# A change to a kernel

A Trainium2 kernel in Tile for eight cores. Each change is traced through the code before it is run; then its result is given, and at the end why.

## The reference

~~~python
import jax, jax.numpy as jnp
from jax import lax
import numpy as np
D_MODEL = 2048
BATCH = 1
SEQ = 256
DEPTH = 2
N_A_LAYERS = DEPTH // 2
N_B_LAYERS = DEPTH - N_A_LAYERS
CONV_WIDTH = 31
N_HEADS = 16
HEAD_DIM = D_MODEL // N_HEADS
D_FF = -(-(8 * D_MODEL) // (3 * 256)) * 256
BRANCHES = ((128, 1), (512, 4), (2048, 16))
BLOCK = 128
RMS_EPS = 1e-6
LN_EPS = 1e-5
kernel_name = "yoco_conformer_dilated_alibi"
def _rmsnorm(x, g):
    xf = x.astype(jnp.float32)
    y = xf * lax.rsqrt(jnp.mean(xf * xf, axis=-1, keepdims=True) + RMS_EPS)
    return (y * g.astype(jnp.float32)).astype(x.dtype)
def _layernorm(x, g, b):
    xf = x.astype(jnp.float32)
    mu = jnp.mean(xf, axis=-1, keepdims=True)
    var = jnp.mean(jnp.square(xf - mu), axis=-1, keepdims=True)
    y = (xf - mu) * lax.rsqrt(var + LN_EPS) * g.astype(jnp.float32) + b.astype(jnp.float32)
    return y.astype(x.dtype)
def _swiglu(h, w_gate, w_up, w_down):
    return (jax.nn.silu(h @ w_gate) * (h @ w_up)) @ w_down
def _conformer_conv(h, w1, b1, dw, dw_b, ln_g, ln_b, w2, b2):
    u = h @ w1 + b1
    a, gate = jnp.split(u, 2, axis=-1)
    u = a * jax.nn.sigmoid(gate)
    u = lax.conv_general_dilated(
        u, dw[:, None, :].astype(u.dtype), window_strides=(1,),
        padding=[(CONV_WIDTH - 1, 0)],
        dimension_numbers=("NWC", "WIO", "NWC"),
        feature_group_count=u.shape[-1]) + dw_b
    u = jax.nn.silu(_layernorm(u, ln_g, ln_b))
    return u @ w2 + b2
def _alibi_slopes():
    h = jnp.arange(1, N_HEADS + 1, dtype=jnp.float32)
    return jnp.exp2(-8.0 * h / N_HEADS)
def _residue_major(t, d):
    b, s, h, e = t.shape
    L = s // d
    return t.reshape(b, L, d, h, e).transpose(0, 2, 1, 3, 4), L
def _shared_branch_kv(k, v):
    out = []
    for window, d in BRANCHES:
        n_off = window // d
        kr, L = _residue_major(k, d)
        vr, _ = _residue_major(v, d)
        nb = -(-L // BLOCK)
        pad = ((0, 0), (0, 0), (n_off, nb * BLOCK - L), (0, 0), (0, 0))
        idx = jnp.arange(nb)[:, None] * BLOCK + jnp.arange(BLOCK + n_off)[None, :]
        out.append((jnp.pad(kr, pad)[:, :, idx], jnp.pad(vr, pad)[:, :, idx]))
    return out
def _dilated_attention(q, branch_kv):
    b, s, h, e = q.shape
    slopes = _alibi_slopes()
    scale = HEAD_DIM ** -0.5
    outs, lses = [], []
    for (window, d), (k_win, v_win) in zip(BRANCHES, branch_kv):
        n_off = window // d
        qr, L = _residue_major(q, d)
        nb = -(-L // BLOCK)
        qr = jnp.pad(qr, ((0, 0), (0, 0), (0, nb * BLOCK - L), (0, 0), (0, 0)))
        qr = qr.reshape(b, d, nb, BLOCK, h, e)
        scores = jnp.einsum("brnqhe,brnkhe->brnhqk", qr, k_win,
                            preferred_element_type=jnp.float32) * scale
        qi = jnp.arange(BLOCK)[:, None]
        kk = jnp.arange(BLOCK + n_off)[None, :]
        j = qi - kk + n_off
        key_idx = jnp.arange(nb)[:, None, None] * BLOCK + kk[None] - n_off
        valid = (j >= 0) & (j <= n_off) & (key_idx >= 0)
        bias = -slopes[:, None, None] * (d * j).astype(jnp.float32)
        logits = jnp.where(valid[None, None, :, None], scores + bias[None, None, None], -jnp.inf)
        m = jnp.max(logits, axis=-1, keepdims=True)
        p = jnp.exp(logits - m)
        den = jnp.sum(p, axis=-1, keepdims=True)
        o = jnp.einsum("brnhqk,brnkhe->brnqhe", p / den, v_win.astype(jnp.float32))
        lse = (m + jnp.log(den))[..., 0].transpose(0, 1, 2, 4, 3)
        o = o.reshape(b, d, nb * BLOCK, h, e)[:, :, :L].transpose(0, 2, 1, 3, 4).reshape(b, s, h, e)
        lse = lse.reshape(b, d, nb * BLOCK, h)[:, :, :L].transpose(0, 2, 1, 3).reshape(b, s, h)
        outs.append(o)
        lses.append(lse)
    w = jax.nn.softmax(jnp.stack(lses, axis=0), axis=0)
    return jnp.sum(w[..., None] * jnp.stack(outs, axis=0), axis=0)
def setup_float32(seed: int = 0) -> dict:
    key = jax.random.key(0)
    ks = jax.random.split(key, 24)
    D, F, W = D_MODEL, D_FF, CONV_WIDTH
    def dense(k, shape, fan_in):
        return jax.random.normal(k, shape, jnp.float32) * (fan_in ** -0.5)
    def gain(k, shape):
        return 1.0 + 0.02 * jax.random.normal(k, shape, jnp.float32)
    def bias(k, shape):
        return 0.02 * jax.random.normal(k, shape, jnp.float32)
    return {
        "x": jax.random.normal(ks[0], (BATCH, SEQ, D), jnp.float32),
        "a_norm_g": gain(ks[1], (N_A_LAYERS, D)),
        "conv_w1": dense(ks[2], (N_A_LAYERS, D, 2 * D), D),
        "conv_b1": bias(ks[3], (N_A_LAYERS, 2 * D)),
        "conv_dw": dense(ks[4], (N_A_LAYERS, W, D), W),
        "conv_dw_b": bias(ks[5], (N_A_LAYERS, D)),
        "conv_ln_g": gain(ks[6], (N_A_LAYERS, D)),
        "conv_ln_b": bias(ks[7], (N_A_LAYERS, D)),
        "conv_w2": dense(ks[8], (N_A_LAYERS, D, D), D),
        "conv_b2": bias(ks[9], (N_A_LAYERS, D)),
        "kv_norm_g": gain(ks[10], (D,)),
        "w_k": dense(ks[11], (D, D), D),
        "w_v": dense(ks[12], (D, D), D),
        "b_norm_g": gain(ks[13], (N_B_LAYERS, D)),
        "w_q": dense(ks[14], (N_B_LAYERS, D, D), D),
        "w_o": dense(ks[15], (N_B_LAYERS, D, D), D),
        "ffn_norm_g": gain(ks[16], (DEPTH, D)),
        "ffn_w_gate": dense(ks[17], (DEPTH, D, F), D),
        "ffn_w_up": dense(ks[18], (DEPTH, D, F), D),
        "ffn_w_down": dense(ks[19], (DEPTH, F, D), F),
        "final_norm_g": gain(ks[20], (D,)),
    }
def reference_float32(x, a_norm_g, conv_w1, conv_b1, conv_dw, conv_dw_b, conv_ln_g, conv_ln_b,
              conv_w2, conv_b2, kv_norm_g, w_k, w_v, b_norm_g, w_q, w_o,
              ffn_norm_g, ffn_w_gate, ffn_w_up, ffn_w_down, final_norm_g):
    b, s, _ = x.shape
    h = x
    shared_kv = None
    for layer in range(DEPTH):
        if layer < N_A_LAYERS:
            a = layer
            h = h + _conformer_conv(_rmsnorm(h, a_norm_g[a]), conv_w1[a], conv_b1[a],
                                    conv_dw[a], conv_dw_b[a], conv_ln_g[a], conv_ln_b[a],
                                    conv_w2[a], conv_b2[a])
        else:
            if layer == N_A_LAYERS:
                kv_in = _rmsnorm(h, kv_norm_g)
                k = (kv_in @ w_k).reshape(b, s, N_HEADS, HEAD_DIM)
                v = (kv_in @ w_v).reshape(b, s, N_HEADS, HEAD_DIM)
                shared_kv = _shared_branch_kv(k, v)
            i = layer - N_A_LAYERS
            q = (_rmsnorm(h, b_norm_g[i]) @ w_q[i]).reshape(b, s, N_HEADS, HEAD_DIM)
            att = _dilated_attention(q, shared_kv).astype(h.dtype).reshape(b, s, D_MODEL)
            h = h + att @ w_o[i]
        h = h + _swiglu(_rmsnorm(h, ffn_norm_g[layer]), ffn_w_gate[layer],
                        ffn_w_up[layer], ffn_w_down[layer])
    return _rmsnorm(h, final_norm_g)
_drawn_inputs = setup_float32
def setup_float32(seed=0):
    import zlib
    import numpy as np
    out = dict(_drawn_inputs(seed))
    spreads = {}
    factors = {'a_norm_g': 3.868,
     'conv_b1': 3.753,
     'conv_ln_g': 3.528,
     'conv_ln_b': 4.124,
     'kv_norm_g': 7.289,
     'b_norm_g': 8.0,
     'ffn_norm_g': 3.105,
     'final_norm_g': 2.864}
    for name, (base, spread) in spreads.items():
        noise = np.random.default_rng([zlib.crc32(name.encode()), seed]).standard_normal(out[name].shape)
        drawn = base * np.exp(spread * noise) if base else spread * noise
        out[name] = __import__('jax').numpy.asarray(drawn.astype(out[name].dtype))
    for name, factor in factors.items():
        out[name] = (out[name] * factor).astype(out[name].dtype)
    return out
def setup_inputs():
    return {k: jnp.asarray(v).astype(jnp.bfloat16) for k, v in setup_float32(0).items()}
def reference(**inputs):
    out = reference_float32(**{k: v.astype(jnp.float32) for k, v in inputs.items()})
    return jax.tree.map(lambda v: v.astype(jnp.bfloat16), out)
~~~

## The kernel

This version passes the check below. Parts that the changes do not touch are left out, as marked.

~~~python
import numpy as np
from concourse import mybir
import concourse.bass as bass
BF = mybir.dt.bfloat16
F16 = mybir.dt.float16
F32 = mybir.dt.float32
A = mybir.ActivationFunctionType
OP = mybir.AluOpType
AX = mybir.AxisListType
ET = mybir.EngineType
NC = 8
D = 2048
FF = 704
W = 31
P = 128
CORES = ("core_a", "core_b", "hbm")
def input_shard_spec():
    last3 = (None, None, CORES)
    return {
        "conv_dw": last3,
        "conv_dw_b": (None, CORES),
        "conv_ln_g": (None, CORES),
# ... lines 23 to 38 left out
    mult = ((d <= 128).astype(np.float64) + (d % 4 == 0) + (d % 16 == 0)) * (d >= 0)
# ... lines 40 to 45 left out
def kernel(tc, ins, outs):
    nc = tc.nc
    V, S, T, G, SY = nc.vector, nc.scalar, nc.tensor, nc.gpsimd, nc.sync
# ... lines 49 to 60 left out
    c32_d = nc.inline_tensor(c32, name="c32")
    bt_d = nc.inline_tensor(_bias_table(), name="btab")
    pid = SY.partition_id()
    pidg = G.partition_id()
    pidv = V.partition_id()
    with tc.sbuf_pool(name="sb", bufs=1) as pool, tc.psum_pool(name="ps", bufs=8) as pp:
        def sb(shape, dt, name, tag=None, bufs=None):
            kw = {}
            if tag:
                kw["tag"] = tag
            if bufs:
                kw["bufs"] = bufs
            return pool.tile(shape, dt, name=name, **kw)
        def bank(dt=F32):
            return pp.tile([P, 512] if dt == F32 else [P, 1024], dt, name="bank", tag="bank")
# ... lines 76 to 79 left out
        r2 = per_t([P, NC, 256], F16, "r2")
# ... lines 81 to 83 left out
        r6 = per_t([P, NC, 256], F16, "r6")
        s2 = per_t([P, NC, 1], F32, "s2")
        s4 = per_t([P, NC, 1], F32, "s4")
        s6 = per_t([P, NC, 1], F32, "s6")
        r6b = per_t([P, 256], F16, "r6b")
        r7 = per_t([P, D], F16, "r7")
        r8 = [r3[t][:].rearrange("p r f -> p (r f)").bitcast(BF) for t in range(2)]
        shared = [t_[:] for grp in (r0, r1, r2, r3, r4, r6, s2, s4, s6, r6b, r7) for t_ in grp]
        with tc.collective(replica_groups=[list(range(8))], shared_outs=shared, sems=30) as cc, \
                tc.manual_schedule(engines={ET.PE, ET.DVE, ET.Activation, ET.Pool, ET.SP}):
            sem_i = [0]
            def send(dst, src, **pat):
                s = cc.sems[sem_i[0]]
                sem_i[0] += 1
                inc = cc.remote_dma_broadcast_einops(dst, src, remote_sem=s, **pat)
                cc.wait_inc(s, inc, acquire=[dst])
            wq_hist = []
            hold = [None]
            def after(ins_, other, why):
                tc.add_manual_dep(ins_, other.name,
                                  mybir.DependencyInfo(mybir.DependencyClass.Sync, mybir.DependencyReason.DATA),
                                  reason=why)
            deep = [3]
            def wload(out, in_):
                depth = deep[0]
                ins_ = SY.dma_start(out=out, in_=in_).ins
                if hold[0] is not None:
                    after(ins_, hold[0], "leave the rings to the exchanges")
                    hold[0] = None
                if len(wq_hist) >= depth:
                    after(ins_, wq_hist[-depth], "keep the DMA rings shallow")
                wq_hist.append(ins_)
            warm = sb([P, 1], F32, "warm")
            V.memset(warm[:], 0.0)
            def table(func):
                S.activation(out=warm[:], in_=warm[:], func=func)
            x_sb = [sb([P, D], BF, f"x{t}", tag=f"xs{t}") for t in range(2)]
            k16 = sb([P, 368], F16, "k16")
            VR = [sb([P, P], BF, f"VR{i}") for i in range(3)]
            rows = {}
            pos = [0, 0, 0]
            def vload(eng, name, ap, n, which=0):
                rows[name] = (which, pos[which])
                eng.dma_start(out=VR[which][pos[which]:pos[which] + n, :], in_=ap)
                pos[which] += n
# ... lines 129 to 132 left out
            ident16 = k16[:, 0:128]
            k32 = sb([P, 256], F32, "k32")
            dwb = sb([1, 256], BF, "dwb")
            vload(G, "lng", ins["conv_ln_g"].rearrange("o (c p) -> (o c) p", p=P), 2, 2)
            G.dma_start(out=k32[:], in_=c32_d[:, :])
            vload(G, "b1a", ins["conv_b1"][:, bass.ds(pidg * 256, 256)].rearrange("o (c p) -> (o c) p", p=P), 2, 2)
            vload(G, "b1g", ins["conv_b1"][:, bass.ds(pidg * 256 + D, 256)].rearrange("o (c p) -> (o c) p", p=P), 2, 2)
            vload(G, "lnb", ins["conv_ln_b"].rearrange("o (c p) -> (o c) p", p=P), 2, 2)
            vload(G, "b2", ins["conv_b2"].rearrange("o (c p) -> (o c) p", p=P), 2, 2)
            vload(G, "fg", ins["ffn_norm_g"].rearrange("o (c p) -> (o c) p", p=P), 4, 2)
            vload(G, "bg", ins["b_norm_g"].rearrange("o (k p) -> (o k) p", p=P), 16, 2)
            vload(G, "kvg", ins["kv_norm_g"].rearrange("(k p) -> k p", p=P), 16, 2)
            G.dma_start(out=dwb[:], in_=ins["conv_dw_b"][:, :])
            identf = k32[:, 0:128]
            w1v = ins["conv_w1"][0].rearrange("(k p) f -> p k f", p=P)
            w1 = []
            def load_x(t):
# ... lines 150 to 163 left out
                for d in range(2):
                    wload(w[:, 4 * d:4 * d + 4, :], w2v[:, 8 * c + 4 * d:8 * c + 4 * d + 4, :])
                w2.append(w)
            def load_gu(l, groups=(0, 1, 2)):
                gv = ins["ffn_w_gate"][l].rearrange("(k p) f -> p k f", p=P)
                uv = ins["ffn_w_up"][l].rearrange("(k p) f -> p k f", p=P)
                res = []
                for g in groups:
                    n = 256 if g < 2 else 192
                    halves = []
                    for c in range(2):
                        w = sb([P, 8, 2 * n], BF, f"gu{l}_{g}{c}", tag=f"gu{g}{c}")
                        kk = 4 if g < 2 else 2
                        for d in range(0, 8, kk):
                            for s_, v_ in ((0, gv), (1, uv)):
                                wload(w[:, d:d + kk, s_ * n:s_ * n + n],
                                      v_[:, 8 * c + d:8 * c + d + kk, 256 * g:256 * g + n])
                        halves.append(w)
                    res.append(halves)
                return res
            gu = load_gu(0)
            def load_dn(l):
                w = sb([P, 6, D], BF, f"dn{l}", tag="dn")
                for k in range(6):
                    r_ = k * P if k < 5 else FF - P
                    for hf in range(2):
                        wload(w[:, k, 1024 * hf:1024 * hf + 1024],
                              ins["ffn_w_down"][l, r_:r_ + P, 1024 * hf:1024 * hf + 1024])
                return w
# ... lines 193 to 202 left out
            def small(name, n=1):
                return sb([P, n], F32, name, tag=f"sm_{name}", bufs=2)
            def work(name, dt=F32, n=256, bufs=2):
                return sb([P, n], dt, name, tag=f"wk_{name}", bufs=bufs)
            def rsqrt(dst, src):
                n = src.shape[0]
                G.tensor_tensor(out=dst, in0=src, in1=mhalf[0:n, :], op=OP.pow)
            identb = sb([P, P], BF, "identb")
            V.tensor_copy(identb[:], ident16)
            VT = [None, None, None]
            def vtrans(i):
                n = pos[i]
                vb = bank(BF)
                T.transpose(vb[:, 0:n], VR[i][0:n, :], identb[0:n, 0:n])
                VT[i] = sb([P, n], F32, f"VT{i}")
                V.tensor_copy(VT[i][:], vb[:, 0:n])
# ... lines 219 to 228 left out
            ps1 = [None, None]
            def x_trans(t, part):
                k0, k1, eng = ((0, 8, V), (8, 14, S), (14, 16, V))[part]
                tb = bank(BF)
# ... lines 233 to 239 left out
                else:
                    for k in range(n):
                        S.activation(out=xgT[:, k0 + k, t * P:(t + 1) * P], in_=tb[:, k * P:(k + 1) * P],
                                     func=A.Copy, scale=vec("ag", k0 + k))
            def warm_up(n):
                wz = bank()
                for i in range(n):
                    T.matmul(wz[:, 0:P], lhsT=oneb[:], rhs=oneb[:], start=True, stop=True)
            def x_sq(t):
                for hf in range(2):
                    S.activation(out=r7[t][:, 1024 * hf:1024 * hf + 1024].bitcast(BF), in_=x_sb[t][:, 1024 * hf:1024 * hf + 1024],
                                 func=A.Square, scale=float(D) ** -0.5, accum_out=ssx[t][:, hf:hf + 1])
            def x_ms(t):
                ms = small("ms")
                V.tensor_scalar(out=ms[:], in0=ssx[t][:, 0:1], scalar1=ssx[t][:, 1:2], scalar2=1e-6, op0=OP.add, op1=OP.add)
                dgx[t] = small("rs")
                rsqrt(dgx[t][:], ms[:])
            def x_dg(t):
                dg = work("dg", F32, P)
                V.tensor_scalar(out=dg[:], in0=identf, scalar1=dgx[t][:], scalar2=None, op0=OP.mult)
                dgx[t] = dg
            def x_own(t):
                V.tensor_copy(xo[:, t, :], x_sb[t][:, bass.ds(pidv * 256, 256)])
            def x_rB(t):
                ps = bank()
                T.matmul(ps[:, 0:P], lhsT=onesf[:], rhs=dgx[t][:], start=True, stop=True)
                rB = sb([P, P], F32, "rB", tag="rB", bufs=2)
                S.activation(out=rB[:], in_=ps[:, 0:P], func=A.Copy)
                rBx[t] = rB
            def taps(eng, lst):
                for c, i in lst:
                    if eng is S:
                        S.activation(out=diag[:, c, i, :], in_=identb[:], func=A.Copy, scale=vec("dw", 2 * i + c))
                    else:
                        eng.tensor_scalar(out=diag[:, c, i, :], in0=identb[:], scalar1=vec("dw", 2 * i + c), scalar2=None, op0=OP.mult)
            def w1_mm(t, cs):
                if ps1[t] is None:
                    ps1[t] = bank()
                for ch in cs:
                    for kt in range(4 * ch, 4 * ch + 4):
                        for m in (2, 3, 0, 1):
                            T.matmul(ps1[t][:, m * P:(m + 1) * P], lhsT=w1[ch][:, kt % 4, m * P:(m + 1) * P],
                                     rhs=xgT[:, kt, t * P:(t + 1) * P], start=(kt == 0 and m == 2), stop=(kt == 15),
                                     skip_group_check=True)
# ... lines 284 to 309 left out
            def conv_stats(t):
                pc = cps[t]
                bs = sb([P, 6], F32, "bs", tag="bs", bufs=2)
                V.bn_stats(out=bs[:], in_=pc[:, 0:256])
                mv = small("mv", 2)
                V.bn_aggr(out=mv[:], in_=bs[:])
                V.scalar_tensor_tensor(out=mv[:, 1:2], in0=mv[:, 0:1], scalar=mv[:, 0:1], in1=mv[:, 1:2], op0=OP.mult, op1=OP.add)
                send(r0[t][:], mv[:], repeat="R p f -> S p R f")
# ... lines 318 to 344 left out
            def square(h32):
                sq = work("sq", BF)
                S.activation(out=sq[:], in_=h32, func=A.Square)
                return sq
            def stats(sq, dst):
                pst = bank()
                for c in range(2):
                    T.matmul(pst[:, 0:1], lhsT=sq[:, c * P:(c + 1) * P], rhs=invd[:], start=(c == 0), stop=(c == 1))
                sp = small("sp")
                V.tensor_scalar(out=sp[:], in0=pst[:, 0:1], scalar1=1e-6 / NC, scalar2=None, op0=OP.add)
                send(dst[:], sp[:], repeat="R p f -> S p R f")
# ... lines 356 to 365 left out
            def w2_out(t):
# ... lines 367 to 370 left out
                    V.tensor_scalar(out=h1[:, c * P:(c + 1) * P], in0=ps[:, c * P:(c + 1) * P], scalar1=vec("b2", c),
                                    scalar2=None, op0=OP.add)
# ... lines 373 to 377 left out
                return square(h1[:])
            def rstd_a(s_):
                s = small("st")
                V.tensor_reduce(out=s[:], in_=s_[:].rearrange("p r o -> p o r"), axis=AX.X, op=OP.add)
                rs = small("rs")
                rsqrt(rs[:], s[:])
                return rs
            def rstd_b(rs):
                dg = work("dg", F32, P)
                V.tensor_scalar(out=dg[:], in0=identf, scalar1=rs[:], scalar2=None, op0=OP.mult)
                return dg
            def rstd_bcast(dg):
                ps = bank()
                T.matmul(ps[:, 0:P], lhsT=onesf[:], rhs=dg[:], start=True, stop=True)
                rB = sb([P, P], F32, "rB", tag="rB", bufs=2)
                S.activation(out=rB[:], in_=ps[:, 0:P], func=A.Copy)
                return rB
            def act_rhs(r, kt):
                return r[:, kt // 2, (kt % 2) * P:(kt % 2 + 1) * P]
            act = [None, None]
            last_mm = [None]
            def gu_mm(t, r, wt, gi, regs=None, ps=None):
                if ps is None:
                    ps = bank()
                for reg in regs if regs is not None else range(4 if gi < 2 else 3):
                    for kt in range(16):
                        T.matmul(ps[:, reg * P:(reg + 1) * P], lhsT=wt[gi][kt // 8][:, kt % 8, reg * P:(reg + 1) * P],
                                 rhs=act_rhs(r, kt), start=(kt == 0), stop=(kt == 15))
                return ps
            def gu_ev(t, ps, gi, rB):
                at = act[t]
                rb2 = rB[:].unsqueeze(1).to_broadcast([P, 2, P])
                g = work("g")
                s = work("s")
                u = work("u")
                V.tensor_tensor(out=g[:].rearrange("p (a n) -> p a n", a=2),
                                in0=ps[:, 0:256].rearrange("p (a n) -> p a n", a=2), in1=rb2, op=OP.mult)
                S.activation(out=s[:], in_=g[:], func=A.Tanh, scale=0.5)
                if gi < 2:
                    V.tensor_tensor(out=u[:].rearrange("p (a n) -> p a n", a=2),
                                    in0=ps[:, 256:512].rearrange("p (a n) -> p a n", a=2), in1=rb2, op=OP.mult)
                    V.scalar_tensor_tensor(out=s[:], in0=s[:], scalar=1.0, in1=g[:], op0=OP.add, op1=OP.mult)
                    V.scalar_tensor_tensor(out=at[:, 2 * gi * P:(2 * gi + 2) * P], in0=s[:], scalar=0.5, in1=u[:],
                                           op0=OP.mult, op1=OP.mult)
                else:
                    V.tensor_tensor(out=u[0:64, 0:P], in0=ps[64:128, P:2 * P], in1=rB[64:128, :], op=OP.mult)
                    V.tensor_tensor(out=u[64:128, 0:P], in0=ps[0:64, 2 * P:3 * P], in1=rB[0:64, :], op=OP.mult)
                    V.tensor_tensor(out=u[64:128, P:2 * P], in0=ps[64:128, 2 * P:3 * P], in1=rB[64:128, :], op=OP.mult)
                    V.scalar_tensor_tensor(out=s[64:128, P:2 * P], in0=s[0:64, P:2 * P], scalar=1.0, in1=g[0:64, P:2 * P],
                                           op0=OP.add, op1=OP.mult)
                    V.scalar_tensor_tensor(out=s[:, 0:P], in0=s[:, 0:P], scalar=1.0, in1=g[:, 0:P], op0=OP.add, op1=OP.mult)
                    V.scalar_tensor_tensor(out=at[:, 4 * P:5 * P], in0=s[:, 0:P], scalar=0.5, in1=u[:, 0:P],
                                           op0=OP.mult, op1=OP.mult)
                    V.scalar_tensor_tensor(out=at[64:128, 5 * P:6 * P], in0=s[64:128, P:2 * P], scalar=0.5,
                                           in1=u[64:128, P:2 * P], op0=OP.mult, op1=OP.mult)
            def new_act(t):
                act[t] = sb([P, 6 * P], F16, "act", tag="act", bufs=2)
                G.memset(act[t][0:64, 5 * P:6 * P], 0.0)
            ev = [0]
            def evac(dst, src):
                ev[0] ^= 1
                if ev[0]:
                    V.tensor_copy(dst, src)
                else:
                    S.activation(out=dst, in_=src, func=A.Copy)
            dsrc = [None, None]
            def dn0(t, w, bs=(0, 1, 2, 3)):
                if bs[0] == 0:
                    dsrc[t] = sb([P, 16 * P], F16, f"s3_{t}", tag=f"xs{t}")
                src = dsrc[t]
                for b in bs:
                    ps = bank()
                    for kts in ((0, 1, 2, 3), (4, 5)):
                        for j in range(4):
                            ct = 4 * b + j
                            for kt in kts:
                                T.matmul(ps[:, j * P:(j + 1) * P], lhsT=w[:, kt, ct * P:(ct + 1) * P],
                                         rhs=act[t][:, kt * P:(kt + 1) * P], start=(kt == 0 and j == 0), stop=(kt == 5),
                                         skip_group_check=True)
                    evac(src[:, b * 512:(b + 1) * 512], ps[:])
                if bs[-1] == 3:
                    send(r3[t][:], src[:].rearrange("p (s f) -> p s f", s=8), rearrange="R p S f -> S p R f")
            def reduce0(t):
                ps = bank()
                for R in range(8):
# ... lines 463 to 471 left out
            def load_qkv():
# ... lines 473 to 482 left out
                wqkv.extend(res[i] for i in range(6))
            def fold_qkv(i, ks):
                w = wqkv[i]
                nm = "bg" if i < 2 else "kvg"
# ... lines 487 to 495 left out
            def qk_mm(t, a):
                ps = bank()
                for c in range(2):
                    for kt in range(16):
                        w = wqkv[2 * a + kt // 8]
                        T.matmul(ps[:, c * P:(c + 1) * P], lhsT=w[:, kt % 8, c * P:(c + 1) * P].bitcast(F16),
                                 rhs=act_rhs(r4[t], kt), start=(kt == 0), stop=(kt == 15))
                return ps
            def qk_ev(t, a, ps, rB):
                dst = (qT, kT)[a]
                V.tensor_tensor(out=dst[:, :, t * P:(t + 1) * P], in0=ps[:, 0:256].rearrange("p (a n) -> p a n", a=2),
                                in1=rB[:].unsqueeze(1).to_broadcast([P, 2, P]), op=OP.mult)
            vps = [None, None]
            def v_mm(t, kts):
                if vps[t] is None:
                    vps[t] = bank()
                for kt in kts:
                    T.matmul(vps[t][:, 0:256], lhsT=act_rhs(r4[t], kt), rhs=wqkv[4 + kt // 8][:, kt % 8, :].bitcast(F16),
                             start=(kt == 0), stop=(kt == 15))
            def v_ev(t, rs):
                V.tensor_scalar(out=vv_[t][:], in0=vps[t][:, 0:256], scalar1=rs[:], scalar2=None, op0=OP.mult)
            def scores(t):
# ... lines 518 to 567 left out
            def wo_mm(t, w, cs):
                if wops[t] is None:
                    wops[t] = bank()
                ps = wops[t]
                for c in cs:
                    for kt in range(16):
                        T.matmul(ps[:, c * P:(c + 1) * P], lhsT=w[:, kt, c * P:(c + 1) * P], rhs=act_rhs(r5[t], kt),
                                 start=(kt == 0), stop=(kt == 15))
            def wo_out(t):
# ... lines 577 to 586 left out
                return square(h3[:]), h3h
            def tok_res(t, h3h):
                tb = bank(F16)
                for c in range(2):
                    T.transpose(tb[:, c * P:(c + 1) * P], h3h[:, c * P:(c + 1) * P], ident16)
                h3t = work("h3t", F16)
                V.tensor_copy(h3t[:], tb[:, 0:256])
                send(r6b[t][:], h3t[:], rearrange="R (S t) c -> S (R t) c")
            def dn1(t, w, bs=(0, 1, 2, 3)):
                if bs[0] == 0:
                    dsrc[t] = sb([P, D], F16, f"s7_{t}", tag=f"xs{t}")
                src = dsrc[t]
                for b in bs:
                    ps = bank()
                    for kt in range(6):
                        T.matmul(ps[:], lhsT=act[t][:, kt * P:(kt + 1) * P], rhs=w[:, kt, b * 512:(b + 1) * 512],
                                 start=(kt == 0), stop=(kt == 5))
                    evac(src[:, b * 512:(b + 1) * 512], ps[:])
                    if t == 1 and b in (1, 3):
                        h_ = slice(512 * (b - 1), 512 * (b + 1))
                        send(r7[t][:, h_], src[:, h_], rearrange="R (S t) c -> S (R t) c")
                if t == 0 and bs[-1] == 3:
                    send(r7[t][:], src[:], rearrange="R (S t) c -> S (R t) c")
            fps = [None, None]
            frs = [None, None]
            def final_b(t, js):
                if js[0] == 0:
                    fps[t] = bank()
# ... lines 615 to 639 left out
            def store(t):
                for c0, c1 in ((0, 2048),) if t == 0 else ((0, 1024), (1024, 2048)):
                    SY.dma_start(out=out[0, t * P:(t + 1) * P, c0:c1], in_=r8[t][:, c0:c1])
# ... lines 643 to 648 left out
            x_trans(0, 1)
            x_trans(0, 2)
            x_sq(0)
            taps(V, tl[:16])
            taps(G, tl[36:42])
            w1_mm(0, [0])
            x_ms(0)
            taps(G, tl[42:48])
            vtrans(2)
            b1gh = sb([P, 2], F32, "b1gh")
            V.tensor_scalar(out=b1gh[:], in0=vec("b1g", 0, 2), scalar1=0.5, scalar2=None, op0=OP.mult)
            taps(V, tl[16:20])
            w1_mm(0, [1])
            x_dg(0)
            w1_mm(0, [2])
            x_rB(0)
            taps(S, tl[27:36])
            taps(V, tl[20:27])
            w1_mm(0, [3])
            glu(0)
            x_trans(1, 1)
            taps(V, tl[48:])
            x_trans(1, 0)
            x_trans(1, 2)
            x_sq(1)
            x_ms(1)
            conv_mm(0)
            conv_stats(0)
            w1_mm(1, [0, 1, 2, 3])
            x_dg(1)
            x_rB(1)
            ln_a(0)
# ... lines 681 to 685 left out
            w2_mm(0, [0, 1])
            q0_ = w2_out(0)
            conv_mm(1, [1])
            conv_stats(1)
            stats(q0_, s2[0])
            new_act(0)
            p0 = gu_mm(0, r2[0], gu, 0)
            dn = load_dn(0)
            load_qkv()
            wo = load_wo()
            rs = rstd_a(s2[0])
            ln_a(1)
            ln_b(1)
            table(A.Exp)
            dg = rstd_b(rs)
            rB = rstd_bcast(dg)
            gu_ev(0, p0, 0, rB)
            btab = sb([P, 2, 256], F32, "btab_sb")
            G.dma_start(out=btab[:].rearrange("p h k -> p (h k)"), in_=bt_d[bass.ds(pidg * P, P), :])
            p1 = gu_mm(0, r2[0], gu, 1)
            gu_ev(0, p1, 1, rB)
            w2_mm(1, [0, 1])
            q1_ = w2_out(1)
            p2 = gu_mm(0, r2[0], gu, 2)
            stats(q1_, s2[1])
            gu_ev(0, p2, 2, rB)
            new_act(1)
            dn0(0, dn)
            rs = rstd_a(s2[1])
            gF = sb([P, 256], BF, "gF")
            for j in range(8):
                G.dma_start(out=gF[16 * j:16 * j + 16, :],
                            in_=ins["final_norm_g"][256 * j:256 * j + 256].partition_broadcast(16))
            fold_qkv(2, range(8))
            fold_qkv(3, range(8))
            dg = rstd_b(rs)
            p0 = gu_mm(1, r2[1], gu, 0)
            rB1 = rstd_bcast(dg)
            rq = reduce0(0)
            gu_ev(1, p0, 0, rB1)
            fold_qkv(0, range(8))
            fold_qkv(1, range(8))
            p1 = gu_mm(1, r2[1], gu, 1)
            stats(rq, s4[0])
            gu_ev(1, p1, 1, rB1)
            rs0 = rstd_a(s4[0])
            dg = rstd_b(rs0)
            pk = qk_mm(0, 1)
# ... lines 734 to 736 left out
            qk_ev(0, 0, pq, rB)
            fold_qkv(4, range(8))
            fold_qkv(5, range(8))
            p2 = gu_mm(1, r2[1], gu, 2, [0])
            pn = scores(0)
            v_mm(0, range(16))
            v_ev(0, rs0)
            gu_mm(1, r2[1], gu, 2, [1], p2)
            pv_t(0, pn)
            gu_mm(1, r2[1], gu, 2, [2], p2)
            pv(0)
            gu_ev(1, p2, 2, rB1)
            gu = load_gu(1)
            dn0(1, dn, [0, 1])
            wo_mm(0, wo, [0, 1])
            q0_, hr0 = wo_out(0)
            dn0(1, dn, [2])
            stats(q0_, s6[0])
            tok_res(0, hr0)
            dn0(1, dn, [3])
            dn = load_dn(1)
            new_act(0)
            rs = rstd_a(s6[0])
            dg = rstd_b(rs)
            p0 = gu_mm(0, r6[0], gu, 0)
            rB = rstd_bcast(dg)
            rq = reduce0(1)
            gu_ev(0, p0, 0, rB)
            p1 = gu_mm(0, r6[0], gu, 1)
            stats(rq, s4[1])
            gu_ev(0, p1, 1, rB)
            rs1 = rstd_a(s4[1])
            dg = rstd_b(rs1)
            pk = qk_mm(1, 1)
            rB1 = rstd_bcast(dg)
            qk_ev(1, 1, pk, rB1)
            pq = qk_mm(1, 0)
            qk_ev(1, 0, pq, rB1)
            p2 = gu_mm(0, r6[0], gu, 2, [0])
            pn = scores(1)
            v_mm(1, range(16))
            v_ev(1, rs1)
            gu_mm(0, r6[0], gu, 2, [1], p2)
            pv_t(1, pn)
            gu_mm(0, r6[0], gu, 2, [2], p2)
            pv(1)
            gu_ev(0, p2, 2, rB)
            new_act(1)
            dn1(0, dn, [0, 1])
            wo_mm(1, wo, [0, 1])
# ... lines 787 to 790 left out
            dn1(0, dn, [3])
            rs = rstd_a(s6[1])
            dg = rstd_b(rs)
            p0 = gu_mm(1, r6[1], gu, 0)
            rB = rstd_bcast(dg)
            gu_ev(1, p0, 0, rB)
            final_b(0, range(8))
            p1 = gu_mm(1, r6[1], gu, 1)
            gu_ev(1, p1, 1, rB)
            final_c(0)
            store(0)
            p2 = gu_mm(1, r6[1], gu, 2)
            gu_ev(1, p2, 2, rB)
            dn1(1, dn)
            warm_up(30)
            final_b(1, range(8))
            final_c(1)
            store(1)
~~~

## The check

Each version is built for the chip and then run in the instruction-level simulator with its race detector on. The run must end, and the outputs must be finite and agree with the reference within bounds. A version can fail by a data race, a semaphore race, a deadlock, NaN or inf, wrong values, a read of memory that it has not written, or a refusal by the build. The simulator fills memory that was never written with NaN and refuses most reads of bytes that still belong to an earlier tile. Tile gives a tile its slot at its first write; tiles of one tag take their slots in the order in which the code first writes them, while other ready work may be reordered; a deadlock over slots is found when the kernel is built. The race detector takes semaphore waits and drains, with what follows from them, as order. Queue order serves between TensorE's matmuls and transposes, except in the row-tile case below; on another engine it does not order a compute instruction's write after an earlier compute instruction's read, whatever the distance. It also counts as data races, when nothing orders them, two engines on one PSUM bank and 32-partition quadrant, reads included; two matmuls from different row tiles of one tiling mode into one bank and quadrant; and two Pool instructions in which different Q7 cores both read or both write the same 16 partitions, the cores being counted from each operand's start partition. A wait on an engine's compute instruction covers its earlier compute instructions. Most reads of SBUF or PSUM bytes last written under another tensor's name are refused, padding included.

## Change 1, to the kernel above

~~~diff
--- before.py
+++ after.py
@@ -61,7 +61,6 @@
     c32_d = nc.inline_tensor(c32, name="c32")
     bt_d = nc.inline_tensor(_bias_table(), name="btab")
     pid = SY.partition_id()
-    pidg = G.partition_id()
     pidv = V.partition_id()
     with tc.sbuf_pool(name="sb", bufs=1) as pool, tc.psum_pool(name="ps", bufs=8) as pp:
         def sb(shape, dt, name, tag=None, bufs=None):
@@ -89,7 +88,7 @@
         r7 = per_t([P, D], F16, "r7")
         r8 = [r3[t][:].rearrange("p r f -> p (r f)").bitcast(BF) for t in range(2)]
         shared = [t_[:] for grp in (r0, r1, r2, r3, r4, r6, s2, s4, s6, r6b, r7) for t_ in grp]
-        with tc.collective(replica_groups=[list(range(8))], shared_outs=shared, sems=30) as cc, \
+        with tc.collective(replica_groups=[list(range(8))], shared_outs=shared, sems=32) as cc, \
                 tc.manual_schedule(engines={ET.PE, ET.DVE, ET.Activation, ET.Pool, ET.SP}):
             sem_i = [0]
             def send(dst, src, **pat):
@@ -119,9 +118,9 @@
                 S.activation(out=warm[:], in_=warm[:], func=func)
             x_sb = [sb([P, D], BF, f"x{t}", tag=f"xs{t}") for t in range(2)]
             k16 = sb([P, 368], F16, "k16")
-            VR = [sb([P, P], BF, f"VR{i}") for i in range(3)]
+            VR = [sb([P, P], BF, f"VR{i}") for i in range(4)]
             rows = {}
-            pos = [0, 0, 0]
+            pos = [0, 0, 0, 0]
             def vload(eng, name, ap, n, which=0):
                 rows[name] = (which, pos[which])
                 eng.dma_start(out=VR[which][pos[which]:pos[which] + n, :], in_=ap)
@@ -133,16 +132,17 @@
             ident16 = k16[:, 0:128]
             k32 = sb([P, 256], F32, "k32")
             dwb = sb([1, 256], BF, "dwb")
+            G.dma_start(out=k32[:], in_=c32_d[:, :])
             vload(G, "lng", ins["conv_ln_g"].rearrange("o (c p) -> (o c) p", p=P), 2, 2)
-            G.dma_start(out=k32[:], in_=c32_d[:, :])
+            vload(G, "lnb", ins["conv_ln_b"].rearrange("o (c p) -> (o c) p", p=P), 2, 2)
+            vload(G, "b2", ins["conv_b2"].rearrange("o (c p) -> (o c) p", p=P), 2, 2)
+            pidg = G.partition_id()
             vload(G, "b1a", ins["conv_b1"][:, bass.ds(pidg * 256, 256)].rearrange("o (c p) -> (o c) p", p=P), 2, 2)
             vload(G, "b1g", ins["conv_b1"][:, bass.ds(pidg * 256 + D, 256)].rearrange("o (c p) -> (o c) p", p=P), 2, 2)
-            vload(G, "lnb", ins["conv_ln_b"].rearrange("o (c p) -> (o c) p", p=P), 2, 2)
-            vload(G, "b2", ins["conv_b2"].rearrange("o (c p) -> (o c) p", p=P), 2, 2)
             vload(G, "fg", ins["ffn_norm_g"].rearrange("o (c p) -> (o c) p", p=P), 4, 2)
-            vload(G, "bg", ins["b_norm_g"].rearrange("o (k p) -> (o k) p", p=P), 16, 2)
-            vload(G, "kvg", ins["kv_norm_g"].rearrange("(k p) -> k p", p=P), 16, 2)
             G.dma_start(out=dwb[:], in_=ins["conv_dw_b"][:, :])
+            vload(G, "bg", ins["b_norm_g"].rearrange("o (k p) -> (o k) p", p=P), 16, 3)
+            vload(G, "kvg", ins["kv_norm_g"].rearrange("(k p) -> k p", p=P), 16, 3)
             identf = k32[:, 0:128]
             w1v = ins["conv_w1"][0].rearrange("(k p) f -> p k f", p=P)
             w1 = []
@@ -164,20 +164,17 @@
                 for d in range(2):
                     wload(w[:, 4 * d:4 * d + 4, :], w2v[:, 8 * c + 4 * d:8 * c + 4 * d + 4, :])
                 w2.append(w)
-            def load_gu(l, groups=(0, 1, 2)):
+            def load_gu(l):
                 gv = ins["ffn_w_gate"][l].rearrange("(k p) f -> p k f", p=P)
                 uv = ins["ffn_w_up"][l].rearrange("(k p) f -> p k f", p=P)
                 res = []
-                for g in groups:
-                    n = 256 if g < 2 else 192
+                for g, (c0, n, kk) in enumerate(((0, 256, 4), (256, 448, 2))):
                     halves = []
                     for c in range(2):
                         w = sb([P, 8, 2 * n], BF, f"gu{l}_{g}{c}", tag=f"gu{g}{c}")
-                        kk = 4 if g < 2 else 2
                         for d in range(0, 8, kk):
                             for s_, v_ in ((0, gv), (1, uv)):
-                                wload(w[:, d:d + kk, s_ * n:s_ * n + n],
-                                      v_[:, 8 * c + d:8 * c + d + kk, 256 * g:256 * g + n])
+                                wload(w[:, d:d + kk, s_ * n:s_ * n + n], v_[:, 8 * c + d:8 * c + d + kk, c0:c0 + n])
                         halves.append(w)
                     res.append(halves)
                 return res
@@ -209,7 +206,7 @@
                 G.tensor_tensor(out=dst, in0=src, in1=mhalf[0:n, :], op=OP.pow)
             identb = sb([P, P], BF, "identb")
             V.tensor_copy(identb[:], ident16)
-            VT = [None, None, None]
+            VT = [None, None, None, None]
             def vtrans(i):
                 n = pos[i]
                 vb = bank(BF)
@@ -396,36 +393,51 @@
                 return r[:, kt // 2, (kt % 2) * P:(kt % 2 + 1) * P]
             act = [None, None]
             last_mm = [None]
-            def gu_mm(t, r, wt, gi, regs=None, ps=None):
-                if ps is None:
-                    ps = bank()
-                for reg in regs if regs is not None else range(4 if gi < 2 else 3):
+            def gu_mm(r, wt, gi, part):
+                lay = {(0, 0): (0, 0, 2), (0, 1): (0, 256, 2), (1, 0): (1, 0, 2), (1, 1): (1, 448, 2),
+                       (2, 0): (1, 256, 2), (2, 1): (1, 704, 2)}
+                tl_, c0, n = lay[(gi, part)]
+                cols = [c0, c0 + P]
+                if gi == 2:
+                    cols = [256, 384] if part == 0 else [768]
+                ps = bank()
+                for reg, col in enumerate(cols):
                     for kt in range(16):
-                        T.matmul(ps[:, reg * P:(reg + 1) * P], lhsT=wt[gi][kt // 8][:, kt % 8, reg * P:(reg + 1) * P],
+                        T.matmul(ps[:, reg * P:(reg + 1) * P], lhsT=wt[tl_][kt // 8][:, kt % 8, col:col + P],
                                  rhs=act_rhs(r, kt), start=(kt == 0), stop=(kt == 15))
                 return ps
-            def gu_ev(t, ps, gi, rB):
-                at = act[t]
-                rb2 = rB[:].unsqueeze(1).to_broadcast([P, 2, P])
+            gst = {}
+            def ev_g(t, ps, gi, rB):
                 g = work("g")
                 s = work("s")
-                u = work("u")
                 V.tensor_tensor(out=g[:].rearrange("p (a n) -> p a n", a=2),
-                                in0=ps[:, 0:256].rearrange("p (a n) -> p a n", a=2), in1=rb2, op=OP.mult)
+                                in0=ps[:, 0:256].rearrange("p (a n) -> p a n", a=2),
+                                in1=rB[:].unsqueeze(1).to_broadcast([P, 2, P]), op=OP.mult)
                 S.activation(out=s[:], in_=g[:], func=A.Tanh, scale=0.5)
                 if gi < 2:
+                    V.scalar_tensor_tensor(out=s[:], in0=s[:], scalar=1.0, in1=g[:], op0=OP.add, op1=OP.mult)
+                else:
+                    u = work("u")
+                    V.tensor_tensor(out=u[0:64, 0:P], in0=ps[64:128, P:2 * P], in1=rB[64:128, :], op=OP.mult)
+                    V.scalar_tensor_tensor(out=s[64:128, P:2 * P], in0=s[0:64, P:2 * P], scalar=1.0, in1=g[0:64, P:2 * P],
+                                           op0=OP.add, op1=OP.mult)
+                    V.scalar_tensor_tensor(out=s[:, 0:P], in0=s[:, 0:P], scalar=1.0, in1=g[:, 0:P], op0=OP.add, op1=OP.mult)
+                    gst[t, "u"] = u
+                gst[t, gi] = s
+            def ev_u(t, ps, gi, rB):
+                at = act[t]
+                s = gst[t, gi]
+                if gi < 2:
+                    u = work("u")
                     V.tensor_tensor(out=u[:].rearrange("p (a n) -> p a n", a=2),
-                                    in0=ps[:, 256:512].rearrange("p (a n) -> p a n", a=2), in1=rb2, op=OP.mult)
-                    V.scalar_tensor_tensor(out=s[:], in0=s[:], scalar=1.0, in1=g[:], op0=OP.add, op1=OP.mult)
+                                    in0=ps[:, 0:256].rearrange("p (a n) -> p a n", a=2),
+                                    in1=rB[:].unsqueeze(1).to_broadcast([P, 2, P]), op=OP.mult)
                     V.scalar_tensor_tensor(out=at[:, 2 * gi * P:(2 * gi + 2) * P], in0=s[:], scalar=0.5, in1=u[:],
                                            op0=OP.mult, op1=OP.mult)
                 else:
-                    V.tensor_tensor(out=u[0:64, 0:P], in0=ps[64:128, P:2 * P], in1=rB[64:128, :], op=OP.mult)
-                    V.tensor_tensor(out=u[64:128, 0:P], in0=ps[0:64, 2 * P:3 * P], in1=rB[0:64, :], op=OP.mult)
-                    V.tensor_tensor(out=u[64:128, P:2 * P], in0=ps[64:128, 2 * P:3 * P], in1=rB[64:128, :], op=OP.mult)
-                    V.scalar_tensor_tensor(out=s[64:128, P:2 * P], in0=s[0:64, P:2 * P], scalar=1.0, in1=g[0:64, P:2 * P],
-                                           op0=OP.add, op1=OP.mult)
-                    V.scalar_tensor_tensor(out=s[:, 0:P], in0=s[:, 0:P], scalar=1.0, in1=g[:, 0:P], op0=OP.add, op1=OP.mult)
+                    u = gst[t, "u"]
+                    V.tensor_tensor(out=u[64:128, 0:P], in0=ps[0:64, 0:P], in1=rB[0:64, :], op=OP.mult)
+                    V.tensor_tensor(out=u[64:128, P:2 * P], in0=ps[64:128, 0:P], in1=rB[64:128, :], op=OP.mult)
                     V.scalar_tensor_tensor(out=at[:, 4 * P:5 * P], in0=s[:, 0:P], scalar=0.5, in1=u[:, 0:P],
                                            op0=OP.mult, op1=OP.mult)
                     V.scalar_tensor_tensor(out=at[64:128, 5 * P:6 * P], in0=s[64:128, P:2 * P], scalar=0.5,
@@ -447,12 +459,12 @@
                 src = dsrc[t]
                 for b in bs:
                     ps = bank()
-                    for kts in ((0, 1, 2, 3), (4, 5)):
+                    for kts in ((0, 1, 4, 5), (2, 3)):
                         for j in range(4):
                             ct = 4 * b + j
                             for kt in kts:
                                 T.matmul(ps[:, j * P:(j + 1) * P], lhsT=w[:, kt, ct * P:(ct + 1) * P],
-                                         rhs=act[t][:, kt * P:(kt + 1) * P], start=(kt == 0 and j == 0), stop=(kt == 5),
+                                         rhs=act[t][:, kt * P:(kt + 1) * P], start=(kt == 0 and j == 0), stop=(kt == 3),
                                          skip_group_check=True)
                     evac(src[:, b * 512:(b + 1) * 512], ps[:])
                 if bs[-1] == 3:
@@ -598,12 +610,12 @@
                 src = dsrc[t]
                 for b in bs:
                     ps = bank()
-                    for kt in range(6):
+                    for kt in (0, 1, 4, 5, 2, 3):
                         T.matmul(ps[:], lhsT=act[t][:, kt * P:(kt + 1) * P], rhs=w[:, kt, b * 512:(b + 1) * 512],
-                                 start=(kt == 0), stop=(kt == 5))
+                                 start=(kt == 0), stop=(kt == 3))
                     evac(src[:, b * 512:(b + 1) * 512], ps[:])
-                    if t == 1 and b in (1, 3):
-                        h_ = slice(512 * (b - 1), 512 * (b + 1))
+                    if t == 1 and b > 0:
+                        h_ = slice(512 * b if b > 1 else 0, 512 * (b + 1))
                         send(r7[t][:, h_], src[:, h_], rearrange="R (S t) c -> S (R t) c")
                 if t == 0 and bs[-1] == 3:
                     send(r7[t][:], src[:], rearrange="R (S t) c -> S (R t) c")
@@ -649,31 +661,31 @@
             x_trans(0, 1)
             x_trans(0, 2)
             x_sq(0)
-            taps(V, tl[:16])
-            taps(G, tl[36:42])
-            w1_mm(0, [0])
+            taps(V, tl[:14])
+            taps(G, tl[36:41])
+            w1_mm(0, [0, 1])
             x_ms(0)
-            taps(G, tl[42:48])
+            taps(G, tl[41:46])
+            taps(S, tl[27:31])
+            taps(V, tl[14:20])
+            x_dg(0)
+            taps(V, tl[20:27])
+            w1_mm(0, [2])
+            x_rB(0)
+            taps(S, tl[31:36])
             vtrans(2)
             b1gh = sb([P, 2], F32, "b1gh")
             V.tensor_scalar(out=b1gh[:], in0=vec("b1g", 0, 2), scalar1=0.5, scalar2=None, op0=OP.mult)
-            taps(V, tl[16:20])
-            w1_mm(0, [1])
-            x_dg(0)
-            w1_mm(0, [2])
-            x_rB(0)
-            taps(S, tl[27:36])
-            taps(V, tl[20:27])
             w1_mm(0, [3])
             glu(0)
             x_trans(1, 1)
-            taps(V, tl[48:])
+            taps(V, tl[46:])
             x_trans(1, 0)
             x_trans(1, 2)
             x_sq(1)
-            x_ms(1)
             conv_mm(0)
             conv_stats(0)
+            x_ms(1)
             w1_mm(1, [0, 1, 2, 3])
             x_dg(1)
             x_rB(1)
@@ -686,10 +698,11 @@
             w2_mm(0, [0, 1])
             q0_ = w2_out(0)
             conv_mm(1, [1])
+            vtrans(3)
             conv_stats(1)
             stats(q0_, s2[0])
             new_act(0)
-            p0 = gu_mm(0, r2[0], gu, 0)
+            g0 = gu_mm(r2[0], gu, 0, 0)
             dn = load_dn(0)
             load_qkv()
             wo = load_wo()
@@ -698,17 +711,23 @@
             ln_b(1)
             table(A.Exp)
             dg = rstd_b(rs)
+            u0 = gu_mm(r2[0], gu, 0, 1)
             rB = rstd_bcast(dg)
-            gu_ev(0, p0, 0, rB)
+            ev_g(0, g0, 0, rB)
+            ev_u(0, u0, 0, rB)
             btab = sb([P, 2, 256], F32, "btab_sb")
             G.dma_start(out=btab[:].rearrange("p h k -> p (h k)"), in_=bt_d[bass.ds(pidg * P, P), :])
-            p1 = gu_mm(0, r2[0], gu, 1)
-            gu_ev(0, p1, 1, rB)
+            g2 = gu_mm(r2[0], gu, 2, 0)
+            ev_g(0, g2, 2, rB)
+            u2 = gu_mm(r2[0], gu, 2, 1)
+            ev_u(0, u2, 2, rB)
             w2_mm(1, [0, 1])
             q1_ = w2_out(1)
-            p2 = gu_mm(0, r2[0], gu, 2)
+            g1 = gu_mm(r2[0], gu, 1, 0)
             stats(q1_, s2[1])
-            gu_ev(0, p2, 2, rB)
+            ev_g(0, g1, 1, rB)
+            u1 = gu_mm(r2[0], gu, 1, 1)
+            ev_u(0, u1, 1, rB)
             new_act(1)
             dn0(0, dn)
             rs = rstd_a(s2[1])
@@ -716,18 +735,24 @@
             for j in range(8):
                 G.dma_start(out=gF[16 * j:16 * j + 16, :],
                             in_=ins["final_norm_g"][256 * j:256 * j + 256].partition_broadcast(16))
+            dg = rstd_b(rs)
             fold_qkv(2, range(8))
+            g0 = gu_mm(r2[1], gu, 0, 0)
+            rB1 = rstd_bcast(dg)
+            ev_g(1, g0, 0, rB1)
             fold_qkv(3, range(8))
-            dg = rstd_b(rs)
-            p0 = gu_mm(1, r2[1], gu, 0)
-            rB1 = rstd_bcast(dg)
+            u0 = gu_mm(r2[1], gu, 0, 1)
             rq = reduce0(0)
-            gu_ev(1, p0, 0, rB1)
+            ev_u(1, u0, 0, rB1)
+            g2 = gu_mm(r2[1], gu, 2, 0)
+            stats(rq, s4[0])
+            ev_g(1, g2, 2, rB1)
             fold_qkv(0, range(8))
+            u2 = gu_mm(r2[1], gu, 2, 1)
+            ev_u(1, u2, 2, rB1)
             fold_qkv(1, range(8))
-            p1 = gu_mm(1, r2[1], gu, 1)
-            stats(rq, s4[0])
-            gu_ev(1, p1, 1, rB1)
+            g1 = gu_mm(r2[1], gu, 1, 0)
+            ev_g(1, g1, 1, rB1)
             rs0 = rstd_a(s4[0])
             dg = rstd_b(rs0)
             pk = qk_mm(0, 1)
@@ -737,50 +762,52 @@
             qk_ev(0, 0, pq, rB)
             fold_qkv(4, range(8))
             fold_qkv(5, range(8))
-            p2 = gu_mm(1, r2[1], gu, 2, [0])
+            u1 = gu_mm(r2[1], gu, 1, 1)
+            ev_u(1, u1, 1, rB1)
             pn = scores(0)
             v_mm(0, range(16))
             v_ev(0, rs0)
-            gu_mm(1, r2[1], gu, 2, [1], p2)
+            gu = load_gu(1)
+            dn0(1, dn, [0])
             pv_t(0, pn)
-            gu_mm(1, r2[1], gu, 2, [2], p2)
+            dn0(1, dn, [1])
             pv(0)
-            gu_ev(1, p2, 2, rB1)
-            gu = load_gu(1)
-            dn0(1, dn, [0, 1])
+            dn0(1, dn, [2, 3])
+            dn = load_dn(1)
             wo_mm(0, wo, [0, 1])
             q0_, hr0 = wo_out(0)
-            dn0(1, dn, [2])
+            rq = reduce0(1)
+            new_act(0)
             stats(q0_, s6[0])
-            tok_res(0, hr0)
-            dn0(1, dn, [3])
-            dn = load_dn(1)
-            new_act(0)
             rs = rstd_a(s6[0])
             dg = rstd_b(rs)
-            p0 = gu_mm(0, r6[0], gu, 0)
+            g0 = gu_mm(r6[0], gu, 0, 0)
+            stats(rq, s4[1])
+            tok_res(0, hr0)
             rB = rstd_bcast(dg)
-            rq = reduce0(1)
-            gu_ev(0, p0, 0, rB)
-            p1 = gu_mm(0, r6[0], gu, 1)
-            stats(rq, s4[1])
-            gu_ev(0, p1, 1, rB)
+            ev_g(0, g0, 0, rB)
+            u0 = gu_mm(r6[0], gu, 0, 1)
+            ev_u(0, u0, 0, rB)
+            g2 = gu_mm(r6[0], gu, 2, 0)
             rs1 = rstd_a(s4[1])
             dg = rstd_b(rs1)
+            ev_g(0, g2, 2, rB)
+            u2 = gu_mm(r6[0], gu, 2, 1)
+            ev_u(0, u2, 2, rB)
             pk = qk_mm(1, 1)
             rB1 = rstd_bcast(dg)
             qk_ev(1, 1, pk, rB1)
             pq = qk_mm(1, 0)
             qk_ev(1, 0, pq, rB1)
-            p2 = gu_mm(0, r6[0], gu, 2, [0])
+            g1 = gu_mm(r6[0], gu, 1, 0)
+            ev_g(0, g1, 1, rB)
             pn = scores(1)
             v_mm(1, range(16))
             v_ev(1, rs1)
-            gu_mm(0, r6[0], gu, 2, [1], p2)
             pv_t(1, pn)
-            gu_mm(0, r6[0], gu, 2, [2], p2)
+            u1 = gu_mm(r6[0], gu, 1, 1)
+            ev_u(0, u1, 1, rB)
             pv(1)
-            gu_ev(0, p2, 2, rB)
             new_act(1)
             dn1(0, dn, [0, 1])
             wo_mm(1, wo, [0, 1])
@@ -791,18 +818,25 @@
             dn1(0, dn, [3])
             rs = rstd_a(s6[1])
             dg = rstd_b(rs)
-            p0 = gu_mm(1, r6[1], gu, 0)
+            g0 = gu_mm(r6[1], gu, 0, 0)
             rB = rstd_bcast(dg)
-            gu_ev(1, p0, 0, rB)
+            ev_g(1, g0, 0, rB)
+            u0 = gu_mm(r6[1], gu, 0, 1)
+            ev_u(1, u0, 0, rB)
             final_b(0, range(8))
-            p1 = gu_mm(1, r6[1], gu, 1)
-            gu_ev(1, p1, 1, rB)
+            g2 = gu_mm(r6[1], gu, 2, 0)
+            ev_g(1, g2, 2, rB)
+            u2 = gu_mm(r6[1], gu, 2, 1)
             final_c(0)
             store(0)
-            p2 = gu_mm(1, r6[1], gu, 2)
-            gu_ev(1, p2, 2, rB)
+            ev_u(1, u2, 2, rB)
+            g1 = gu_mm(r6[1], gu, 1, 0)
+            ev_g(1, g1, 1, rB)
+            u1 = gu_mm(r6[1], gu, 1, 1)
+            ev_u(1, u1, 1, rB)
             dn1(1, dn)
-            warm_up(30)
-            final_b(1, range(8))
+            final_b(1, range(4))
+            warm_up(10)
+            final_b(1, range(4, 8))
             final_c(1)
             store(1)
~~~

### Trace

1. Hunks in order.
- `pidg` is created later on Pool. `sems` goes from 30 to 32. `VR`, `pos` and `VT` grow from 3 to 4 entries.
- The Pool loads are reordered; `bg` and `kvg` move to `VR[3]`, rows 0 to 31.
- `load_gu` loads two groups in place of three: tags `gu00`, `gu01` of [P,8,512], and `gu10`, `gu11` of [P,8,896].
- `gu_mm` loses `t`, `regs` and `ps`, gains `part`, takes columns from a table and uses one bank per part.
- `gu_ev` is split into `ev_g` and `ev_u`, with `gst` holding `s` and `u` (tags `wk_g`, `wk_s`, `wk_u`).
- `dn0` and `dn1` sum kt in the order 0,1,4,5,2,3; the t=1 `r7` exchange becomes three sends.
- The main sequence moves taps, `vtrans`, `x_ms`, FFN parts, `reduce0(1)`, `tok_res`, loads and `warm_up`.

2. Small-vector loads. `VR[2]` now receives lng, lnb, b2, b1a, b1g (2 rows each) and fg (4), so `pos[2]`=14. `VR[3]` receives 16+16=32. `vtrans(i)` transposes only `VR[i][0:n, :]`, so no unwritten row is read. `vtrans(3)` precedes the first `fold_qkv(2, ...)`, which names "bg" or "kvg". `vtrans(2)` precedes `b1gh` and `glu(0)`. The body of `vec` is left out. Every printed use of `pidg` follows its new definition.

3. Taps. Slices are V `[:14]`, `[14:20]`, `[20:27]`; S `[27:31]`, `[31:36]`; G `[36:41]`, `[41:46]`; V `[46:]`. They cover the list without gap or overlap, all before `conv_mm(0)`.

4. Space. Old gu tags per partition: 2×8192 + 2×8192 + 2×6144 = 45056 bytes. New: 2×8192 + 2×8·896·2 = 16384 + 28672 = 45056. Equal. One more `VR` row of 256 bytes and a `VT` of 128 bytes are a small growth; the total cannot be formed from the printed lines.

5. Loads of the wide tile. For g=1, c0=256, n=448, kk=2. With s_=0, `w[:, d:d+kk, 0:448]` takes gate columns `v_[..., 256:704]`. With s_=1, `w[..., 448:896]` takes up columns 256:704. So tile column x below 448 is gate column 256+x, and tile column x from 448 on is up column 256+(x−448). All 896 columns are written for d=0,2,4,6.

6. Does `gu_mm` choose matching columns for gi=0 and gi=1? (0,0): gate 0 and 128. (0,1): tile columns 256 and 384, which are up 0:256. (1,0): columns 0 and 128, gate 256:512. (1,1): columns 448 and 576, up 256:512. Each `s` meets its own `u`, stored in act blocks 0-1 and 2-3. These agree.

7. Does it for gi=2? First recall the old layout: tile of 384 columns, gate 512:704 in 0:192, up 512:704 in 192:384. Old reg 1 was columns 128:256, that is gate 640:704 on partitions 0-63 and up 512:576 on partitions 64-127. Old reg 2 was up 576:704.

New: the line `cols = [256, 384] if part == 0 else [768]` overrides the table.
- Column 256:384 is gate 512:640. Correct.
- Column 384:512 is tile 384:448, gate 640:704, on output partitions 0-63, and tile 448:512 on output partitions 64-127. By step 5, tile 448:512 is up 256+0 to 256+64, up 256:320.
- Column 768:896 is up 256+320=576 to 704. Correct.

The needed up 512:576 is tile 448+256=704 to 768. No gi=2 column range includes it, since part 1 starts at 768; no other call reads it, as (1,1) ends at 704. So the 64 columns at up 512:576 are never multiplied.

8. Who consumes the mistaken half? `ev_g` for gi 2 runs `V.tensor_tensor(out=u[0:64, 0:P], in0=ps[64:128, P:2 * P], in1=rB[64:128, :], op=OP.mult)`. That reads up 256:320. `ev_u` then forms `at[:, 4 * P:5 * P]` from `s[:, 0:P]` and `u[:, 0:P]`. Partitions 0-63 of `s` are gate 512:576. The product silu(gate 512+i)·up(256+i) stands where silu(gate 512+i)·up(512+i) belongs. Could the down weights be permuted to suit? `load_dn` still takes rows `r_ = k * P` for k=4, rows 512:640, unchanged. Nothing compensates, and a permutation could not restore up columns that are never used.

9. Size of the error. On every core 64 of 704 hidden units, 9.1 percent, are products with an unrelated up column, in both FFN layers and for both token halves. The wrong and right products are of the same spread and uncorrelated, so the FFN output is off by about sqrt(2·0.091)=0.43 of its own size. The error enters layer 0's residual and then the attention and second FFN. The `ffn_norm_g` factor of 3.105 makes the FFN output no minor term beside the residual. The values stay finite.

10. Remaining gi=2 evacuation. `u[64:128, 0:P]` from `ps[0:64, 0:P]` and `u[64:128, P:2P]` from `ps[64:128, 0:P]` read the one region that part 1 writes. Part 0 writes all of `ps[:, 0:256]`, which `ev_g` reads. Each VectorE instruction has at most one PSUM tensor. No unwritten read appears here.

11. Slots. Could `s` or `u` of two buffers lock? Each printed `ev_g` has its `ev_u` before the next FFN `ev_g`. `rB` in the second half lives beside `rB1` in the other of two slots. The left-out `scores` may use tags; nothing printed shows a cycle. Each FFN part uses one bank, read soon after.

12. `dn0` sums. Start is at kt=0, j=0; the four j regions' kt=0 matmuls follow, with bits cleared over the bank, so regions 1 to 3 overwrite at their first matmul as the Trainium skill states for PSUM. Order 0,1,4,5 then 2,3 ends with kt=3, stop. FFN block order 0, 2, 1 of gi fills act blocks 0-1, 4-5, 2-3 accordingly; `new_act` zeroes `act[0:64, 5P:6P]`.

13. `dn1` sends for t=1: b=1 gives 0:1024, b=2 gives 1024:1536, b=3 gives 1536:2048. One more send than before, and `sems` rose by two. Every core issues the same send order, so the indices match. `final_b`, whose reads of `r7` matter, is partly left out.

14. Moved loads and reductions. `load_gu(1)` stands after the last traced use of layer 0's gu, `u1` for t=1. `load_dn(1)` stands after `dn0(1, dn, [2, 3])`. `reduce0(1)` follows that send on every core. No cross-core wait is placed ahead of its producer in the printed sequence.

15. Forecast. The certain fault is the column base 384 spanning into up 256:320 in a tile whose up half now begins at up 256. It acts on every schedule and stays finite. No build refusal, lock or race was found in the printed lines. The outputs should disagree with the reference well beyond rounding.

Verdict before the run: it gives wrong values (chance of passing: 3 in 100).

### Result

The version gave wrong values.

~~~text
AssertionError: relative error 8.861017e-01 > 2e-2
assert 0.8861017407099085 < 0.02
~~~

## Trying a fix

Step 7 of the trace finds it: gi=2 takes tile columns 384:512, whose upper half is up 256:320 instead of 512:576. The relative error 8.861017e-01 against 2e-2 is that wrong product, carried through both layers. Storing up 512:704 ahead of up 256:512 restores the seam.

~~~diff
--- before.py
+++ after.py
@@ -169,11 +169,13 @@
                 uv = ins["ffn_w_up"][l].rearrange("(k p) f -> p k f", p=P)
                 res = []
-                for g, (c0, n, kk) in enumerate(((0, 256, 4), (256, 448, 2))):
+                lays = ((256, 4, ((0, gv, 0, 256), (256, uv, 0, 256))),
+                        (448, 2, ((0, gv, 256, 448), (448, uv, 512, 192), (640, uv, 256, 256))))
+                for g, (n, kk, parts) in enumerate(lays):
                     halves = []
                     for c in range(2):
                         w = sb([P, 8, 2 * n], BF, f"gu{l}_{g}{c}", tag=f"gu{g}{c}")
                         for d in range(0, 8, kk):
-                            for s_, v_ in ((0, gv), (1, uv)):
-                                wload(w[:, d:d + kk, s_ * n:s_ * n + n], v_[:, 8 * c + d:8 * c + d + kk, c0:c0 + n])
+                            for o_, v_, c0, m in parts:
+                                wload(w[:, d:d + kk, o_:o_ + m], v_[:, 8 * c + d:8 * c + d + kk, c0:c0 + m])
                         halves.append(w)
                     res.append(halves)
@@ -395,10 +397,10 @@
             last_mm = [None]
             def gu_mm(r, wt, gi, part):
-                lay = {(0, 0): (0, 0, 2), (0, 1): (0, 256, 2), (1, 0): (1, 0, 2), (1, 1): (1, 448, 2),
-                       (2, 0): (1, 256, 2), (2, 1): (1, 704, 2)}
+                lay = {(0, 0): (0, 0, 2), (0, 1): (0, 256, 2), (1, 0): (1, 0, 2), (1, 1): (1, 640, 2),
+                       (2, 0): (1, 256, 2), (2, 1): (1, 512, 2)}
                 tl_, c0, n = lay[(gi, part)]
                 cols = [c0, c0 + P]
                 if gi == 2:
-                    cols = [256, 384] if part == 0 else [768]
+                    cols = [256, 384] if part == 0 else [512]
                 ps = bank()
                 for reg, col in enumerate(cols):
~~~

Columns 384:512 become gate 640:704 with up 512:576, 512:640 become up 576:704, and 640:896 up 256:512, so every hidden unit meets its own up column. Tiles and matmul counts stay; each load_gu issues eight more DMAs, all ordered by Tile. The main risk is a second value fault or a race that the numeric failure hid, perhaps in left-out lines. Chance of passing: 85 in 100.

The patched version passed the check.

The run confirms the new packing order together with the matching columns, which cures the fault; the patched version was not run on a chip. It adds no wait beyond those that `wload` and Tile give the added loads. It gives up the change's saving in loads: each `load_gu` issues 32 DMAs again, as before the change, where the failing version issued 24. Part 1 of gi=2 could instead take the two 128-column ranges from tile columns 704 and 768, with `ev_g` and `ev_u` rewritten to suit; that needs 16 more matmuls in each such call and was not tried.

## Why change 1 failed

The rule comes from the code: `gu_mm` takes 128 adjacent tile columns per region, so the order in which `load_gu` packs them decides which hidden units meet. Before the change, a separate third tile held 192 gate columns followed at once by their own up columns, so the region across the seam was right. A chip would compute the same wrong products, since the fault is plain indexing (not run).

The trace in hindsight. Steps 5 to 8 decided it; recounted, they hold. Two slips, without effect. Step 4 counts the new `VT` of 128 bytes as growth, though `VT[2]` loses the same 32 columns of four bytes, so of these two only the `VR` tile adds to the total. Step 12 says "the four j regions' kt=0 matmuls follow". Only three follow the starting one, each after the previous region's kt 0, 1, 4 and 5. Step 9's 0.43 is an estimate for one FFN output with the wrong and right products taken as uncorrelated, not the reported relative error, whose formula is not printed. Steps 2, 11 and 13 rested partly on left-out `vec`, `scores` and `final_b`. The patched version keeps the vector loads, the split evacuation, the kt order and the three sends, so the result settles those doubts for this check. The trace named no second fault, and the run showed none.

To carry over. When two weight blocks are packed into one wider tile, recompute every 128-column range that straddled a boundary in the old tile, and list which source columns no range reads any more.
